# A change to a kernel

A Trainium2 kernel in raw Bass for eight cores. Each change is traced through the code before it is run; then its result is given, and at the end why.

## The inputs

From the reference program:

~~~python
D_MODEL = 1024
BATCH = 8
SEQ = 4096
DEPTH = 1
D_ATTN = D_MODEL // 2
D_LRU = D_MODEL - D_ATTN
DIFF_HEAD_DIM = 64
N_DIFF_HEADS = D_ATTN // (2 * DIFF_HEAD_DIM)
DIFF_V_DIM = 2 * DIFF_HEAD_DIM
Q_BLOCK = 128
NUM_BUCKETS = 32
MAX_DISTANCE = 128
LRU_BLOCKS = 8
LRU_BLOCK_DIM = D_LRU // LRU_BLOCKS
CONV_WIDTH = 4
LRU_C = 8.0
D_FF = int(math.ceil(D_MODEL * 8 / 3 / 256) * 256)
D_IN = 3 * D_ATTN + 2 * D_LRU
NORM_EPS = 1e-6
def setup_inputs(seed: int = 0) -> dict:
    key = jax.random.key(seed)
    ks = jax.random.split(key, 24)
    f32 = jnp.float32
    def nrm(k, shape, scale):
        return jax.random.normal(k, shape, f32) * scale
    def gain(k, shape):
        return 1.0 + 0.05 * jax.random.normal(k, shape, f32)
    u = jax.random.uniform(ks[13], (DEPTH, 2, D_LRU), f32, 0.9, 0.999)
    a0 = u ** (1.0 / LRU_C)
    lru_lambda = jnp.log(a0) - jnp.log1p(-a0)
    return {
        "x": jax.random.normal(ks[0], (BATCH, SEQ, D_MODEL), f32),
        "attn_norm_g": gain(ks[1], (DEPTH, D_MODEL)),
        "w_in": nrm(ks[2], (DEPTH, D_MODEL, D_IN), D_MODEL ** -0.5),
        "lambda_q1": nrm(ks[3], (DEPTH, DIFF_HEAD_DIM), 0.1),
        "lambda_k1": nrm(ks[4], (DEPTH, DIFF_HEAD_DIM), 0.1),
        "lambda_q2": nrm(ks[5], (DEPTH, DIFF_HEAD_DIM), 0.1),
        "lambda_k2": nrm(ks[6], (DEPTH, DIFF_HEAD_DIM), 0.1),
        "subln_g": gain(ks[7], (DEPTH, DIFF_V_DIM)),
        "rel_bias": nrm(ks[8], (NUM_BUCKETS, N_DIFF_HEADS), 0.5),
        "conv_w": nrm(ks[9], (DEPTH, CONV_WIDTH, D_LRU), CONV_WIDTH ** -0.5),
        "conv_b": nrm(ks[10], (DEPTH, D_LRU), 0.01),
        "w_rg": nrm(ks[11], (DEPTH, 2, LRU_BLOCKS, LRU_BLOCK_DIM, LRU_BLOCK_DIM), LRU_BLOCK_DIM ** -0.5),
        "b_rg": nrm(ks[12], (DEPTH, 2, D_LRU), 0.01),
        "w_ig": nrm(ks[14], (DEPTH, 2, LRU_BLOCKS, LRU_BLOCK_DIM, LRU_BLOCK_DIM), LRU_BLOCK_DIM ** -0.5),
        "b_ig": nrm(ks[15], (DEPTH, 2, D_LRU), 0.01),
        "lru_lambda": lru_lambda,
        "w_out": nrm(ks[16], (DEPTH, D_MODEL, D_MODEL), D_MODEL ** -0.5),
        "ffn_norm_g": gain(ks[17], (DEPTH, D_MODEL)),
        "w_gate": nrm(ks[18], (DEPTH, D_MODEL, D_FF), D_MODEL ** -0.5),
        "w_up": nrm(ks[19], (DEPTH, D_MODEL, D_FF), D_MODEL ** -0.5),
        "w_down": nrm(ks[20], (DEPTH, D_FF, D_MODEL), D_FF ** -0.5),
        "final_norm_g": gain(ks[21], (D_MODEL,)),
    }
~~~

## The kernel

This version passes the check below. Parts that the changes do not touch are left out, as marked.

~~~python
import math
import contextlib
import numpy as np
import ml_dtypes
import concourse.bass as bass
import concourse.mybir as mybir
from concourse.bass_utils import run_bass_kernel_spmd
F32 = mybir.dt.float32
BF16 = mybir.dt.bfloat16
ALU = mybir.AluOpType
AF = mybir.ActivationFunctionType
AXX = mybir.AxisListType.X
P = 128
T = 4096
D = 1024
NT = T // P
TB = 512
NB = T // TB
DC = D // P
D_IN = 2560
D_FF = 2816
FC = D_FF // P
NH = 4
EPS = 1e-6
LAMBDA_INIT = 0.8 - 0.6 * math.exp(-0.3 * 0)
GV_LEN = 1280
STRIP_W = 1153
PC_G1, PC_G2, PC_CW, PC_CB, PC_BR, PC_BI, PC_LL, PC_SG = 0, 8, 16, 32, 36, 44, 52, 60
CC_NLAM, CC_SG, CC_CS, CC_CS2 = 0, 1, 2, 10
UNITS = [(h, qb) for qb in range(NB - 1, -1, -1) for h in range(NH)]
NU = len(UNITS)
NSTEP = NU * NT
NPT = 6
LAG = 3
VW = 130
OCOLS = 3 * 129
OUT = [(w, s) for w in range(2) for s in range(4)]
def is_near(g):
    u, kt = divmod(g, NT)
    delta = kt * P - UNITS[u][1] * TB
    return -218 < delta < 602
NEAR_BEFORE = [0]
for _g in range(NSTEP):
    NEAR_BEFORE.append(NEAR_BEFORE[-1] + (1 if is_near(_g) else 0))
def close_at(u):
    qb = UNITS[u + 1][1]
    return 1 if qb >= 2 else (7 if qb == 0 else 11)
class Chain:
    def __init__(self, sem):
        self.sem = sem
        self.n = 0
    def link(self, ins):
        self.n += 1
        ins.then_inc(self.sem, 1)
        return self.n
class Kern:
    pass
def dram_tensors(k, nc):
    def din(name, shape, dt=F32):
        return nc.dram_tensor(name, list(shape), dt, kind="ExternalInput").ap()
    def scratch(name, shape, dt=BF16):
        return nc.dram_tensor(name, list(shape), dt, kind="Internal").ap()
# ... lines 63 to 75 left out
    k.out_d = nc.dram_tensor("out", [T, D], F32, kind="ExternalOutput").ap()
# ... lines 77 to 85 left out
    k.gv_t = nc.dram_tensor("gv_scr", [NH, GV_LEN], F32, kind="Internal")
# ... lines 87 to 91 left out
COLS = {"X": 1536, "V": 1024, "K": 512, "G": 2048, "Q": 0}
def pool_consts(k, pool):
    pool.memset(k.hal[:], 0.0).then_inc(k.s_zero, 1)
    for i in range(2):
        pool.memset(k.XR[i][:, TB + 3:TB + 4], 0.0).then_inc(k.s_zero, 1)
    for what in "XVKG":
        c0 = COLS[what]
        pool.dma_start(out=k.w_in[:, :, c0:c0 + 512], in_=k.w_in_v[:, :, c0:c0 + 512]).then_inc(k.d_win[what], 16)
    pool.dma_start(out=k.wbd[:], in_=k.wbd_d).then_inc(k.d_wbd, 16)
    pool.dma_start(out=k.w_in[:, :, 0:512], in_=k.w_in_v[:, :, 0:512]).then_inc(k.d_win["Q"], 16)
    pool.memset(k.Vt[:, :, :, P:P + 1], 1.0)
def load_x(k, sp, t):
    if t >= XT:
        sp.wait_ge(k.s_nb, t - XT + 1)
    sp.dma_start(out=k.xt[t % XT][:], in_=k.x_d[t * P:(t + 1) * P, :]).then_inc(k.d_xt[t % XT], 16)
def sp_consts(k, sp):
    load_x(k, sp, 0)
    sp.dma_start(out=k.prm[:], in_=k.prm_d).then_inc(k.d_prm, 16)
    sp.dma_start(out=k.ident[:], in_=k.ident_d).then_inc(k.d_prm, 16)
    for t in range(1, 4):
        load_x(k, sp, t)
    sp.dma_start(out=k.lamv, in_=k.lamv_d).then_inc(k.d_lam, 16)
    for t in range(4, 8):
        load_x(k, sp, t)
    sp.wait_ge(k.s_gv, 3)
    sp.dma_start(out=k.gv_t.ap(), in_=k.gv_sb).then_inc(k.d_gv, 16)
def gv_cols(n):
    return min(512, GV_LEN - n * 512)
def gv_bank(k, n):
    return k.pj[3][0:NH, :] if n == 2 else k.pzt[0:NH, n, :]
def pe_consts(k, pe):
    pe.wait_ge(k.d_rel, 32)
    for n in range(3):
        m = pe.matmul(gv_bank(k, n)[:, 0:gv_cols(n)], lhsT=k.relb[:], rhs=k.oh[:, n * 512:n * 512 + gv_cols(n)], start=True, stop=True)
    m.then_inc(k.s_gvm, 1)
# ... lines 127 to 149 left out
DVE_CONSTS = 8
def act_loads(k, act):
    act.dma_start(out=k.relb[:], in_=k.relb_d).then_inc(k.d_rel, 16)
    act.dma_start(out=k.oh, in_=k.oh_d).then_inc(k.d_rel, 16)
def act_consts(k, act):
    act.wait_ge(k.d_prm, 32)
    act.activation(out=k.tmpc[:, 4:12], in_=k.prm[:, PC_LL:PC_LL + 8], func=AF.Exp, scale=-1.0).then_inc(k.s_act0, 1)
    act.wait_ge(k.s_act0, 1)
    act.activation(out=k.tmpc[:, 4:12], in_=k.tmpc[:, 4:12], func=AF.Ln, bias=1.0).then_inc(k.s_act0, 1)
    act.wait_ge(k.s_dve0, 4)
    act.activation(out=k.tmpc[:, 2:4], in_=k.tmpc[:, 0:2], func=AF.Exp).then_inc(k.s_act0, 1)
XT = 4
RING = 3
GROUPS = [(w, c) for w, cs in (("X", (0, 1)), ("V", (0, 1)), ("X", (2, 3)), ("V", (2, 3)), ("K", (0, 1, 2, 3)),
                               ("G", (0, 1, 2, 3)), ("Q", (0, 1, 2, 3))) for c in cs]
NG = len(GROUPS)
def group(i, what, c):
    return NG * i + GROUPS.index((what, c))
def bank(k, what, c):
    return k.pj[GROUPS.index((what, c)) % 4]
def width(i):
    return TB + 1 if i == NB - 1 else TB
def first(i):
    return 1 if i == 0 else 0
def tokens(i):
    return slice(i * TB - 1 + first(i), i * TB - 1 + width(i))
TURN_AFTER = (5, 8, 10, 12)
def wait_kept(k, pe, i, what, c):
    pe.wait_ge({"X": k.s_xev, "V": k.s_vk, "K": k.s_kk, "G": k.s_gk, "Q": k.s_qk}[what], 4 * i + c + 1)
# ... lines 179 to 200 left out
def pool_front(k, pool):
    def gated(m, d):
        W = width(m // 4)
        pool.wait_ge(k.s_ri, 4 * m + 2 * d + 2)
        I = k.I[:, m % 4, d, 0:W]
        pool.tensor_tensor(out=I, in0=I, in1=k.XC[:, m % 4, 0:W], op=ALU.mult).then_inc(k.s_ix, 1)
    for m in range(4 * NB):
        for d in range(2):
            gated(m, d)
        if 2 <= m < 2 + 2 * FRONT_CASTS and m % 2 == 0:
            cast(k, pool, (m - 2) // 2)
def pe_front(k, pe):
    def turn(t):
        pe.wait_ge(k.s_nb, t + 1)
        if t >= 2:
            pe.wait_ge(k.s_nT, t - 1)
        for j in range(DC):
            m = pe.transpose(out=k.ptr[t % 2][:, j, :], in_=k.nb[t % 2][:, j * P:(j + 1) * P], identity=k.ident[:])
        m.then_inc(k.s_tr, 1)
    def project(i, what, c, j0=0, n=DC):
        if j0 == 0:
            wait_group(i, what, c)
# ... lines 223 to 233 left out
    def wait_group(i, what, c):
        g = GROUPS.index((what, c))
        if g >= 4:
            wait_kept(k, pe, i, *GROUPS[g - 4])
        elif i:
            wait_kept(k, pe, i - 1, *GROUPS[NG + g - 4])
        if i == 0 and c == 0:
            pe.wait_ge(k.d_win[what], 16)
        if i == 0 and g == 3:
            pe.wait_ge(k.s_gv, 3)
    def gate(i, r):
# ... lines 245 to 252 left out
        else:
            pe.wait_ge(k.s_ri, max(q - 1, 16 * i))
            pe.matmul(k.pzt[:, 2 * (q % 2), :], lhsT=w, rhs=k.XCb[:, c, 0:TB], start=True, stop=True)
            g = pe.matmul(k.pzt[:, 2 * (q % 2) + 1, 0:1], lhsT=w, rhs=k.XCb[:, c, TB:TB + 1], start=True, stop=True)
# ... lines 257 to 274 left out
def act_front(k, act):
    own = Chain(k.s_st)
    squared = {}
    def square(t):
        act.wait_ge(k.d_xt[t % XT], 16 * (t // XT + 1))
        if t >= 2:
            act.wait_ge(k.s_tr, t - 1 if t < 4 else 4 * (t // 4))
            act.wait_ge(own.sem, squared[t - 2])
        squared[t] = own.link(act.activation(out=k.nb[t % 2][:], in_=k.xt[t % XT][:], func=AF.Square, accum_out=k.stat[:, t:t + 1]))
    def rstd(t, n):
        act.wait_ge(own.sem, own.n)
        own.link(act.activation(out=k.stat[:, NT + t:NT + t + n], in_=k.stat[:, t:t + n], func=AF.Ln, scale=1.0 / D, bias=EPS))
        act.wait_ge(own.sem, own.n)
        act.activation(out=k.stat[:, 2 * NT + t:2 * NT + t + n], in_=k.stat[:, NT + t:NT + t + n], func=AF.Exp,
                       scale=-0.5).then_inc(k.s_rstd, 1)
    def keep_v(i, c):
        act.wait_ge(k.s_pj, group(i, "V", c) + 1)
        act.copy(out=k.Vt[:, 4 * i + c, :, 0:P], in_=bank(k, "V", c)[:].rearrange("p (h d) -> p h d", h=NH)).then_inc(k.s_vk, 1)
    def keep_g(i, c):
        act.wait_ge(k.s_pj, group(i, "G", c) + 1)
        if i:
            act.wait_ge(k.d_st[c], 32 * i)
        act.activation(out=k.st[c][:], in_=bank(k, "G", c)[:], func=AF.Gelu_apprx_tanh).then_inc(k.s_gk, 1)
    def sigmoid(i, r):
        c, d, typ = r // 4, r % 4 // 2, r % 2
# ... lines 300 to 310 left out
    def decay(m):
        b, c = divmod(m, 4)
        W = width(b)
# ... lines 314 to 327 left out
    def root(m):
        U = k.U[:, m % RING, :, 0:width(m // 4)]
        act.wait_ge(k.s_sq, 2 * (m + 1))
        act.activation(out=U, in_=U, func=AF.Ln, scale=-1.0, bias=1.0).then_inc(k.s_ln, 1)
        act.wait_ge(k.s_ln, m + 1)
        act.activation(out=U, in_=U, func=AF.Exp, scale=0.5).then_inc(k.s_le, 1)
# ... lines 334 to 365 left out
def dve_front(k, dve):
    own = Chain(k.s_lru)
    def scale(t):
        dve.wait_ge(k.s_rstd, t + 1 if t < 4 else 4 + t // 4)
        if t >= 2:
            dve.wait_ge(k.s_tr, t - 1)
        dve.tensor_scalar(out=k.nb[t % 2][:], in0=k.xt[t % XT][:], scalar1=k.stat[:, 2 * NT + t:2 * NT + t + 1], scalar2=None,
                          op0=ALU.mult).then_inc(k.s_nb, 1)
    def keep_turned(t):
        i, s = divmod(t, 4)
        dve.wait_ge(k.s_tr, t + 1)
        if i >= 2 and s == 0:
            dve.wait_ge(k.s_pj, NG * (i - 1))
        dve.tensor_tensor(out=k.nT[i % 2][:, :, s * P:(s + 1) * P], in0=k.ptr[t % 2][:],
                          in1=k.prm[:, PC_G1:PC_G1 + DC].unsqueeze(2).to_broadcast([P, DC, P]), op=ALU.mult).then_inc(k.s_nT, 1)
    def keep_x(i, c):
        X = k.XR[c % 2]
        dve.wait_ge(k.s_xc, 4 * i + c - 1) if 4 * i + c >= 2 else dve.wait_ge(k.s_zero, 3)
        if 4 * i + c >= 2:
            dve.wait_ge(own.sem, own.n)
        own.link(dve.tensor_copy(out=X[:, 0:3], in_=k.hal[:, c, :]))
        dve.wait_ge(k.s_pj, group(i, "X", c) + 1)
        dve.tensor_copy(out=X[:, 3:TB + 3], in_=bank(k, "X", c)[:]).then_inc(k.s_xev, 1)
    def conv(i, c):
        m = 4 * i + c
        W = width(i)
        X, XC = k.XR[c % 2], k.XC[:, c, 0:W]
# ... lines 393 to 407 left out
    def cast(i, c):
        m = 4 * i + c
        W = width(i)
        dve.wait_ge(k.s_xc, m + 1)
        if i:
            dve.wait_ge(k.s_g, 4 * (m - 3))
        dve.tensor_copy(out=k.XCb[:, c, 0:W], in_=k.XC[:, c, 0:W]).then_inc(k.s_xcb, 1)
    def scan(m):
        b, c = divmod(m, 4)
        W, cols = width(b), slice(first(b), width(b))
        U = k.U[:, m % RING, :, 0:W]
# ... lines 419 to 424 left out
        H = k.U[:, m % RING, 0, cols]
        dve.tensor_tensor_scan(out=H, data0=k.A[:, m % RING, 0, cols], data1=H, initial=k.carry[:, c:c + 1] if b else 0.0,
                               op0=ALU.mult, op1=ALU.add).then_inc(k.s_scan, 1)
    def carry(m):
        b, c = divmod(m, 4)
        W = width(b)
        dve.wait_ge(k.s_scan, m + 1)
        dve.tensor_copy(out=k.carry[:, c:c + 1], in_=k.U[:, m % RING, 0, W - 1:W]).then_inc(k.s_car, 1)
    def keep_k(i, c):
        dve.wait_ge(k.s_pj, group(i, "K", c) + 1)
        dve.tensor_copy(out=k.kT[:, c, i * TB:(i + 1) * TB], in_=bank(k, "K", c)[:]).then_inc(k.s_kk, 1)
    def keep_q(i, c):
        dve.wait_ge(k.s_pj, group(i, "Q", c) + 1)
        dve.wait_ge(k.d_st[c], 32 * i + 16)
        dve.tensor_scalar(out=k.st[c][:], in0=bank(k, "Q", c)[:], scalar1=0.125, scalar2=None, op0=ALU.mult).then_inc(k.s_qk, 1)
    dve.wait_ge(k.d_prm, 32)
    for t in range(4):
# ... lines 442 to 446 left out
    for i in range(NB + 1):
# ... lines 448 to 487 left out
        for c in range(4):
            if i + 1 < NB:
                keep_turned(t0 + c)
            if i < NB:
                keep_q(i, c)
            if i + 1 < NB and c < 2:
                scale(t0 + c + 2)
CASTS = [("out", r) for r in range(DC)] + [("gate", r) for r in range(DC)] + [("up", r) for r in range(DC)] + \
        [("down", r) for r in range(FC)]
FRONT_CASTS = 13
CAST_STEPS = [26 + 9 * n for n in range(11)] + [128 + 4 * n for n in range(22)]
def cast(k, pool, n):
    what, r = CASTS[n]
    src, dst = {"out": (k.w_out_d, k.w_out_b), "gate": (k.w_gate_d, k.w_gate_b), "up": (k.w_up_d, k.w_up_b),
                "down": (k.w_down_d, k.w_down_b)}[what]
    done = k.d_cast_down[r >= F0[1]] if what == "down" else k.d_cast[what]
    pool.dma_start(out=dst[r * P:(r + 1) * P, :], in_=src[r * P:(r + 1) * P, :]).then_inc(done, 16)
FH = (12, 10)
F0 = (0, 12)
USES = []
# ... lines 508 to 514 left out
NUSE = len(USES)
LOADS = [("out", eh, n2) for n2 in range(2) for eh in range(2)]
# ... lines 517 to 519 left out
    LOADS += [("down", _h, _n2, _t) for _n2 in range(2) for _t in range(3)]
NLOAD = len(LOADS)
WR = 6
HR = 5
FILL = 1.08
MM, TP = 0.216, 0.058
def use(i, *what):
    return NUSE * i + USES.index(what)
def load(i, *what):
    return NLOAD * i + LOADS.index(what)
def close_step(u):
    base = NT * (u + 1)
    if u == NU - 1:
        return base + 3
    return base + (close_at(u) if u < NH else max(close_at(u), 3))
def norm_step(u):
    return close_step(u) + (6 if u < NH else 4)
def turn_step(u):
    return close_step(u) + (10 if u < NH else 5)
def turned_step(u):
    return turn_step(u) + 1
def start_step(i):
    s = turned_step(NH * (i + 1) - 1) + 1
    return s + s % 2
FFN_FROM = start_step(0)
def slot(k, g):
    return k.ps_f if g < FFN_FROM and g % 2 else k.ps_s
def block(i):
    return NB - 1 - i
def scan_step(k, u):
    s = NT * u + (24 if UNITS[u][1] < 4 else 12)
    i = u // NH
    return max(s, k.at[use(i - 2, "U", FC - 1)] + 1) if i >= 2 else s
def resume(program, g, due):
    while due is not None and due <= g:
        due = next(program, None)
    return due
def sp_weave(k, sp):
    def load_q(u):
        h, qb = UNITS[u]
        if u >= 2:
            sp.wait_ge(k.s_s, NT * (u - 1))
        sp.dma_start(out=k.q2[u % 2][:], in_=k.q_s[:, h, qb * TB:(qb + 1) * TB]).then_inc(k.d_q[u % 2], 16)
    def load_strip(h):
        src = bass.AP(tensor=k.gv_t, offset=h * GV_LEN, ap=[[1, P], [1, STRIP_W]])
        sp.dma_start(out=k.strip32[:, h, :], in_=src).then_inc(k.d_strip[h], 16)
    def load_lru(u):
        i, c = divmod(u, 4)
        blk = slice(block(i) * TB, (block(i) + 1) * TB)
        if u:
            sp.wait_ge(k.s_y, u)
        for dst, src in ((k.A2, k.a_s), (k.U2, k.u_s), (k.H2, k.h_s), (k.G2, k.g_s)):
            sp.dma_start(out=dst[:], in_=src[:, c, blk]).then_inc(k.d_lru, 16)
    def weights():
        for i in range(NB):
            for what in LOADS:
                n = load(i, *what)
                yield k.at[k.last[n - WR]] if n >= WR else (60 + 10 * n if n < 4 else 130)
                if i == 0 and what in (("out", 0, 0), ("gate", 0), ("up", 0)):
                    sp.wait_ge(k.d_cast[what[0]], 16 * DC)
                if i == 0 and what[0] == "down" and what[2:] == (0, 0):
                    sp.wait_ge(k.d_cast_down[what[1]], 16 * FH[what[1]])
                if n >= WR:
                    sp.wait_ge(k.s_ffn, k.last[n - WR] + 1)
                if what[0] == "out":
                    _, eh, n2 = what
                    src = k.w_out_v[:, 4 * eh:4 * eh + 4, n2 * 512:(n2 + 1) * 512]
                    dst = k.wr[n % WR][:].rearrange("p (e n) -> p e n", e=4)
                elif what[0] == "down":
                    _, h, n2, t = what
                    f0, f1 = F0[h] + 4 * t, min(F0[h] + 4 * t + 4, F0[h] + FH[h])
                    src = k.w_down_v[:, f0:f1, n2 * 512:(n2 + 1) * 512]
                    dst = k.wr[n % WR][:].rearrange("p (e n) -> p e n", e=4)[:, 0:f1 - f0, :]
                else:
                    src = (k.w_gate_v if what[0] == "gate" else k.w_up_v)[:, :, what[1] * 256:(what[1] + 1) * 256]
                    dst = k.wr[n % WR][:].rearrange("p (j n) -> p j n", j=DC)
                sp.dma_start(out=dst, in_=src).then_inc(k.d_w[n % WR], 16)
    def tiles():
        for t in range(4 * NB + HR):
            if t >= HR:
                i, s = divmod(t - HR, 4)
                r0 = block(i) * TB + s * P
                yield k.at[use(i, "D", 1, 1, s)] + 5
                sp.wait_ge(k.s_ot, t - HR + 1)
                sp.dma_start(out=k.out_d[r0:r0 + P, :], in_=k.hblk[t % HR][:]).then_inc(k.d_ot[t % HR], 16)
            if t < 4 * NB:
                i, s = divmod(t, 4)
                r0 = block(i) * TB + s * P
                if t >= HR:
                    yield k.at[use((t - HR) // 4, "D", 1, 1, (t - HR) % 4)] + 6
                    sp.wait_ge(k.d_ot[t % HR], 16 * (t // HR))
                else:
# ... lines 612 to 617 left out
    load_q(1)
    for h in range(1, NH):
        load_strip(h)
    for p in range(RING):
# ... lines 622 to 629 left out
    for g in range(k.end):
        u, kt = divmod(g, NT)
        if g < NSTEP:
            if kt == 0 and 2 <= u + 1 < NU:
                load_q(u + 1)
            if u + 1 < NU and g == scan_step(k, u) + 3:
                load_lru(u + 1)
        w_due = resume(w, g, w_due)
# ... lines 638 to 640 left out
def pool_weave(k, pool):
    def rstd_heads(u):
        pool.wait_ge(k.s_var, u + 1)
        if u:
            pool.wait_ge(k.s_on, u)
        pool.tensor_scalar(out=k.rs[:], in0=k.var[:], scalar1=P * EPS, scalar2=None, op0=ALU.add).then_inc(k.s_eps, 1)
        pool.wait_ge(k.s_eps, u + 2)
        pool.tensor_tensor(out=k.rs[:], in0=k.rs[:], in1=k.mhalf[:], op=ALU.pow).then_inc(k.s_rstdo, 1)
    def rstd_tile(c, squares):
        pool.wait_ge(k.s_sq2, squares)
        own.link(pool.tensor_tensor(out=k.rsf[:, c:c + 1], in0=k.stat2[:, 2 * c:2 * c + 1], in1=k.stat2[:, 2 * c + 1:2 * c + 2],
                                    op=ALU.add))
        pool.wait_ge(own.sem, own.n)
        own.link(pool.tensor_scalar(out=k.rsf[:, c:c + 1], in0=k.rsf[:, c:c + 1], scalar1=D * EPS, scalar2=None, op0=ALU.add))
        pool.wait_ge(own.sem, own.n)
        pool.tensor_tensor(out=k.rsf[:, c:c + 1], in0=k.rsf[:, c:c + 1], in1=k.mhalf[:, 0:1], op=ALU.pow).then_inc(k.s_rsf, 1)
    def norms():
        for i in range(NB):
            for s in range(4):
                yield k.at[use(i, "O", s, 1)] + (2 if s == 3 else 3)
                rstd_tile(s, 16 * i + 2 * s + 2)
            for s in range(4):
                yield k.at[use(i, "D", 1, 1, s)] + 3
                rstd_tile(4 + s, 16 * i + 12 + s + 1)
    own = Chain(k.s_psum)
    pool.memset(k.mhalf[:], -0.5).then_inc(k.s_eps, 1)
    n = norms()
    due = next(n)
    for g in range(k.end):
        if g in CAST_STEPS:
            pool.wait_ge(k.s_pv, g - LAG)
            cast(k, pool, FRONT_CASTS + CAST_STEPS.index(g))
        v = min(g // NT, NU) - 1
        if v >= 0 and g == close_step(v) + 3:
            rstd_heads(v)
        due = resume(n, g, due)
def out_region(k, r):
    return k.ps_o[:, r // 3, (r % 3) * 129:(r % 3) * 129 + 129]
def pe_weave(k, pe):
    def scores(g):
        u, kt = divmod(g, NT)
        h, _ = UNITS[u]
        if g > FFN_FROM:
            pe.wait_ge(k.s_p, g)
        elif g >= 2:
            pe.wait_ge(k.s_p, g - 1)
        if kt == 0:
            pe.wait_ge(k.d_q[u % 2], 16 * (u // 2 + 1))
        for w in range(2):
            rows = slice(w * 64, (w + 1) * 64)
            m = pe.matmul(slot(k, g)[:, w, :], lhsT=k.kT[rows, h, kt * P:(kt + 1) * P], rhs=k.q2[u % 2][rows, :],
                          start=True, stop=True)
        m.then_inc(k.s_s, 1)
    def values(g):
        u, kt = divmod(g, NT)
        h, _ = UNITS[u]
        if is_near(g):
            pe.wait_ge(k.s_mul, NEAR_BEFORE[g] + 1)
        else:
            pe.wait_ge(k.s_p, g + 1)
        for r, (w, s) in enumerate(OUT):
            if kt == 0 and r % 3 == 0:
                if u:
                    pe.wait_ge(k.s_oo, 3 * (u - 1) + r // 3 + 1)
            m = pe.matmul(out_region(k, r), lhsT=k.PT[g % NPT][:, w, s * P:(s + 1) * P], rhs=k.Vt[:, kt, h, 0:129],
                          start=(kt == 0 and r % 3 == 0), stop=(kt == NT - 1 and r in (2, 5, 7)))
        m.then_inc(k.s_pv, 1)
    def turn(u):
        pe.wait_ge(k.s_on, u + 1)
        if u:
            pe.wait_ge(k.s_mixa, u)
        for s in range(4):
            t = pe.transpose(out=k.ps_t[:, s, :], in_=k.on[:, s, :], identity=k.ident[:])
        t.then_inc(k.s_tro, 1)
    k.at, k.bank, k.last = {}, {}, {}
    newest = [None] * 4
    def open_bank(r):
        free = range(4 if k.step > NSTEP else 2)
        b = min(free, key=lambda n: -1 if newest[n] is None else newest[n])
        if newest[b] is not None:
            pe.wait_ge(k.s_free, newest[b] + 1)
        elif b < 2:
            pe.wait_ge(k.s_p, FFN_FROM)
        else:
            pe.wait_ge(k.s_p, NSTEP)
        newest[b] = r
        k.bank[r] = (k.ps_f if b < 2 else k.ps_s)[:, b % 2, :]
        return k.bank[r]
    def end_use(r, m):
        m.then_inc(k.s_ffn, 1)
        k.at[r] = k.step
    def slot_of(i, *what):
        n = load(i, *what)
        pe.wait_ge(k.d_w[n % WR], 16 * (n // WR + 1))
        return slot_now(i, *what)
    def slot_now(i, *what):
        n = load(i, *what)
        return k.wr[n % WR][:].rearrange("p (j n) -> p j n", j=DC if what[0] in ("gate", "up") else 4)
    def ffn(i):
        mix = k.mix[i % 2]
        def out_projection(s, n2):
            r = use(i, "O", s, n2)
            bank = open_bank(r)
            for e in range(DC):
                w = (slot_of if s == 0 and e % 4 == 0 else slot_now)(i, "out", e // 4, n2)
                m = pe.matmul(bank, lhsT=mix[:, e, s * P:(s + 1) * P], rhs=w[:, e % 4, :], start=(e == 0), stop=(e == DC - 1))
                if e == DC - 1:
                    end_use(r, m)
                yield MM
            for eh in range(2):
                k.last[load(i, "out", eh, n2)] = r
        def turn_norm(s):
            while k.step < k.at[use(i, "O", s, 1)] + (4 if s == 3 else 5):
                yield None
            r = use(i, "T", s)
            bank = open_bank(r).bitcast(BF16).rearrange("p (j q) -> p j q", j=DC)
            pe.wait_ge(k.s_nb2, 4 * i + s + 1)
            for j in range(DC):
                m = pe.transpose(out=bank[:, j, :], in_=k.nb2[s % 2][:, j * P:(j + 1) * P], identity=k.ident[:])
                if j == DC - 1:
                    end_use(r, m)
                yield TP
        def gate_up(what, load_what, f):
            r = use(i, what, f)
            bank = open_bank(r)
            w = (slot_of if f % 2 == 0 else slot_now)(i, load_what, f // 2)
            for j in range(DC):
                m = pe.matmul(bank, lhsT=w[:, j, f % 2 * P:(f % 2 + 1) * P], rhs=mix[:, j, :], start=(j == 0), stop=(j == DC - 1))
                if j == DC - 1:
                    end_use(r, m)
                yield MM
            k.last[load(i, load_what, f // 2)] = r
        def down(h, n2, s):
            r = use(i, "D", h, n2, s)
            bank = open_bank(r)
            for f in range(FH[h]):
                if s == 0 and n2 == 0:
                    pe.wait_ge(k.s_free, use(i, "U", F0[h] + f) + 1)
                w = (slot_of if s == 0 and f % 4 == 0 else slot_now)(i, "down", h, n2, f // 4)
                m = pe.matmul(bank, lhsT=k.actT[:, f, s * P:(s + 1) * P], rhs=w[:, f % 4, :], start=(f == 0), stop=(f == FH[h] - 1))
                if f == FH[h] - 1:
                    end_use(r, m)
                yield MM
            for t in range(3):
                k.last[load(i, "down", h, n2, t)] = r
        while k.step < start_step(i):
            yield None
        pe.wait_ge(k.s_mixa, NH * (i + 1))
        pe.wait_ge(k.s_y, 4 * (i + 1))
        for s in range(3):
            yield from out_projection(s, 0)
            yield from out_projection(s, 1)
        yield from turn_norm(0)
        yield from out_projection(3, 0)
        yield from out_projection(3, 1)
        for s in range(1, 4):
            yield from turn_norm(s)
        while k.step < k.at[use(i, "T", 3)] + 2:
            yield None
        pe.wait_ge(k.s_free, use(i, "T", 3) + 1)
        for h in range(2):
            for f in range(F0[h], F0[h] + FH[h]):
                yield from gate_up("G", "gate", f)
                yield from gate_up("U", "up", f)
            for n2 in range(2):
                for s in range(4):
                    yield from down(h, n2, s)
    def ffns():
        for i in range(NB):
            yield from ffn(i)
    def fill(due):
        while due > 0:
            cost = next(filler, 0)
            if cost == 0:
                k.over = True
                return 0
            if cost is None:
                return 0
            due -= cost
        return due
    filler = ffns()
    k.over, k.step, due = False, 0, 0.0
    while not k.over:
        g = k.step
        if g < NSTEP:
            scores(g)
        v = min(g // NT, NU) - 1
        if v >= 0 and g == turn_step(v):
            turn(v)
        due = fill(due + FILL)
        if LAG <= g < NSTEP + LAG:
            values(g - LAG)
        k.step += 1
    k.end = k.step + 10
def act_weave(k, act):
    own = Chain(k.s_sq2)
    def strip(h):
        act.wait_ge(k.s_farb, 2 * (h + 1))
        act.activation(out=k.strip32[:, h, :], in_=k.strip32[:, h, :], func=AF.Exp).then_inc(k.s_strip, 1)
    def exponentials(g):
# ... lines 841 to 843 left out
        if is_near(g):
            n = NEAR_BEFORE[g]
            if n >= 2:
                act.wait_ge(k.s_mul, n - 1)
            act.activation(out=k.P32[n % 2][:], in_=slot(k, g)[:], func=AF.Exp).then_inc(k.s_p, 1)
        else:
            if g >= NPT:
                act.wait_ge(k.s_pv, g - NPT + 1)
            side = 1 if kt * P > qb * TB else 0
            act.activation(out=k.PT[g % NPT][:], in_=slot(k, g)[:], func=AF.Exp,
                           bias=k.farb[:, h, side:side + 1]).then_inc(k.s_p, 1)
    def square(r, t, c):
        act.wait_ge(k.s_free, r + 1)
        if own.n:
            act.wait_ge(own.sem, own.n)
        n2 = c % 2
        own.link(act.activation(out=k.tg[:, n2, :], in_=k.hblk[t % HR][:, n2 * 512:(n2 + 1) * 512], func=AF.Square,
                                accum_out=k.stat2[:, c:c + 1]))
    def tanh(i, f):
        r = use(i, "G", f)
        act.wait_ge(k.s_ffn, r + 1)
        act.wait_ge(own.sem, own.n)
        if f >= 2:
            act.wait_ge(k.s_free, use(i, "U", f - 2) + 1)
        act.activation(out=k.tg[:, f % 2, :], in_=k.bank[r], func=AF.Tanh, scale=0.5).then_inc(k.s_tanh, 1)
    def ffns():
        for i in range(NB):
            for s in range(4):
                for n2 in range(2):
                    r = use(i, "O", s, n2)
                    yield k.at[r] + (1 if s == 3 else 2)
                    square(r, 4 * i + s, 2 * s + n2)
            for h in range(2):
                for f in range(F0[h], F0[h] + FH[h]):
                    yield k.at[use(i, "G", f)]
                    tanh(i, f)
            for n2 in range(2):
                for s in range(4):
                    r = use(i, "D", 1, n2, s)
                    yield k.at[r] + 2
                    square(r, 4 * i + s, 8 + 2 * s + n2)
    strip(0)
    a = ffns()
    due = next(a)
    for g in range(k.end):
        if g < NSTEP:
            exponentials(g)
            u, kt = divmod(g, NT)
            if kt == 20 and u + 1 < NH:
                strip(u + 1)
        due = resume(a, g, due)
def dve_weave(k, dve):
    own = Chain(k.s_close)
    def add_bias(g):
        u, kt = divmod(g, NT)
        h, qb = UNITS[u]
        J = kt * P - qb * TB + 640
        if u < NH:
            dve.wait_ge(k.s_strip, h + 1)
        dve.wait_ge(k.s_p, g + 1)
        if g >= NPT:
            dve.wait_ge(k.s_pv, g - NPT + 1)
        dve.tensor_tensor(out=k.PT[g % NPT][:], in0=k.P32[NEAR_BEFORE[g] % 2][:],
                          in1=k.strip32[:, h, J:J - TB:-1].unsqueeze(1).to_broadcast([P, 2, TB]),
                          op=ALU.mult).then_inc(k.s_mul, 1)
    def keep_output(u):
        dve.wait_ge(k.s_pv, NT * (u + 1))
        if own.n:
            dve.wait_ge(own.sem, own.n)
            dve.wait_ge(k.s_var, u)
        for bank in range(3):
            n = 3 if bank < 2 else 2
            dve.tensor_copy(out=k.oo[:, 3 * bank:3 * bank + n, :],
                            in_=k.ps_o[:, bank, 0:129 * n].rearrange("p (r d) -> p r d", r=n)).then_inc(k.s_oo, 1)
    def divide(u):
        dve.wait_ge(k.s_oo, 3 * (u + 1))
        own.link(dve.reciprocal(out=k.rz[:], in_=k.oo[:, :, P:P + 1]))
        dve.wait_ge(own.sem, own.n)
        own.link(dve.tensor_scalar(out=k.rz[:, 4:8, :], in0=k.rz[:, 4:8, :], scalar1=k.cst[:, CC_NLAM:CC_NLAM + 1],
                                   scalar2=None, op0=ALU.mult))
        dve.wait_ge(own.sem, own.n)
        own.link(dve.tensor_tensor(out=k.oo[:, :, 0:P], in0=k.oo[:, :, 0:P], in1=k.rz[:].to_broadcast([P, 8, P]), op=ALU.mult))
    def subtract(u):
        dve.wait_ge(own.sem, own.n)
        own.link(dve.tensor_tensor(out=k.diff[:], in0=k.oo[:, 0:4, 0:P], in1=k.oo[:, 4:8, 0:P], op=ALU.add))
        dve.wait_ge(own.sem, own.n)
        own.link(dve.tensor_tensor(out=k.oo[:, 0:4, 0:P], in0=k.diff[:], in1=k.diff[:], op=ALU.mult))
    def variance(u):
        dve.wait_ge(own.sem, own.n)
        dve.reduce_sum(out=k.var[:], in_=k.oo[:, 0:4, 0:P], axis=AXX).then_inc(k.s_var, 1)
    def normalize(u):
        dve.wait_ge(k.s_rstdo, u + 1)
        if u:
            dve.wait_ge(k.s_tro, u)
        dve.tensor_tensor(out=k.on[:], in0=k.diff[:], in1=k.rs[:].unsqueeze(2).to_broadcast([P, 4, P]),
                          op=ALU.mult).then_inc(k.s_on, 1)
    def mix_free(u):
        if u >= 2 * NH:
            dve.wait_ge(k.s_ffn, use(u // NH - 2, "U", FC - 1) + 1)
    def keep_turned(u):
        i, h = divmod(u, NH)
        mix_free(u)
        dve.wait_ge(k.s_tro, u + 1)
        dve.tensor_scalar(out=k.mix[i % 2][:, h, :], in0=k.ps_t[:].rearrange("p s q -> p (s q)"),
                          scalar1=k.cst[:, CC_SG:CC_SG + 1], scalar2=None, op0=ALU.mult).then_inc(k.s_mixa, 1)
    def far_bias(h):
        dve.wait_ge(k.d_strip[h], 16)
        for i, cc in enumerate((0, STRIP_W - 1)):
            dve.tensor_copy(out=k.farb[:, h, i:i + 1], in_=k.strip32[:, h, cc:cc + 1]).then_inc(k.s_farb, 1)
    def backward(u):
        i, c = divmod(u, 4)
        mix_free(u)
        dve.wait_ge(k.d_lru, 64 * (u + 1))
        if i:
            dve.wait_ge(k.s_car2, u - 3)
        dve.tensor_tensor_scan(out=k.U2[:, ::-1], data0=k.A2[:, ::-1], data1=k.U2[:, ::-1],
                               initial=k.carry2[:, c:c + 1] if i else 0.0, op0=ALU.mult, op1=ALU.add).then_inc(k.s_scan2, 1)
    def add_forward(u):
        c = u % 4
        dve.wait_ge(k.s_scan2, u + 1)
        dve.tensor_copy(out=k.carry2[:, c:c + 1], in_=k.U2[:, 0:1]).then_inc(k.s_car2, 1)
        dve.tensor_tensor(out=k.H2[:], in0=k.H2[:], in1=k.U2[:], op=ALU.add).then_inc(k.s_h2, 1)
    def gated(u):
        i, c = divmod(u, 4)
        dve.wait_ge(k.s_car2, u + 1)
        dve.wait_ge(k.s_h2, u + 1)
        dve.tensor_tensor(out=k.mix[i % 2][:, 4 + c, :], in0=k.H2[:], in1=k.G2[:], op=ALU.mult).then_inc(k.s_y, 1)
    def add_residual(r, t, n2):
        cols = slice(n2 * 512, (n2 + 1) * 512)
        dve.wait_ge(k.s_ffn, r + 1)
        dve.tensor_tensor(out=k.hblk[t % HR][:, cols], in0=k.hblk[t % HR][:, cols], in1=k.bank[r],
                          op=ALU.add).then_inc(k.s_free, 1)
    def scale(i, s):
        t = 4 * i + s
        dve.wait_ge(k.s_rsf, 8 * i + s + 1)
        if t >= 2:
            dve.wait_ge(k.s_ffn, use((t - 2) // 4, "T", (t - 2) % 4) + 1)
        dve.tensor_scalar(out=k.nb2[s % 2][:], in0=k.hblk[t % HR][:], scalar1=k.rsf[:, s:s + 1], scalar2=math.sqrt(D),
                          op0=ALU.mult, op1=ALU.mult).then_inc(k.s_nb2, 1)
    def keep_norm(i, s):
        r = use(i, "T", s)
        dve.wait_ge(k.s_ffn, r + 1)
        dve.tensor_tensor(out=k.mix[i % 2][:, :, s * P:(s + 1) * P],
                          in0=k.bank[r].bitcast(BF16).rearrange("p (j q) -> p j q", j=DC),
                          in1=k.prm[:, PC_G2:PC_G2 + DC].unsqueeze(2).to_broadcast([P, DC, P]), op=ALU.mult).then_inc(k.s_free, 1)
    def finish(i, s):
        t = 4 * i + s
        dve.wait_ge(k.s_rsf, 8 * i + 4 + s + 1)
        dve.wait_ge(k.s_gfin, 1)
        dve.scalar_tensor_tensor(out=k.hblk[t % HR][:], in0=k.hblk[t % HR][:], scalar=k.rsf[:, 4 + s:5 + s],
                                 in1=k.gfin[:], op0=ALU.mult, op1=ALU.mult).then_inc(k.s_ot, 1)
    def ffns():
        def out_tile(i, s, n2):
            t = 4 * i + s
            r = use(i, "O", s, n2)
            if n2 == 0:
                dve.wait_ge(k.d_h[t % HR], 16 * (t // HR + 1))
            add_residual(r, t, n2)
        yield 100
        dve.wait_ge(k.d_gfin, 16)
        dve.tensor_scalar(out=k.gfin[:], in0=k.gfin[:], scalar1=math.sqrt(D), scalar2=None, op0=ALU.mult).then_inc(k.s_gfin, 1)
        for i in range(NB):
            for s in range(4):
                for n2 in range(2):
                    yield k.at[use(i, "O", s, n2)]
                    out_tile(i, s, n2)
                if s:
                    yield k.at[use(i, "O", s - 1, 1)] + 4
                    scale(i, s - 1)
                if s == 2:
                    yield k.at[use(i, "T", 0)]
                    keep_norm(i, 0)
            for s in (1, 2):
                yield k.at[use(i, "T", s)]
                keep_norm(i, s)
            yield k.at[use(i, "O", 3, 1)] + 3
            scale(i, 3)
            yield k.at[use(i, "T", 3)]
            keep_norm(i, 3)
            for h in range(2):
                for f in range(F0[h], F0[h] + FH[h]):
                    r = use(i, "G", f)
                    yield k.at[r]
                    dve.wait_ge(k.s_tanh, FC * i + f + 1)
                    dve.scalar_tensor_tensor(out=k.tg[:, f % 2, :], in0=k.tg[:, f % 2, :], scalar=1.0, in1=k.bank[r],
                                             op0=ALU.add, op1=ALU.mult).then_inc(k.s_free, 1)
                    r = use(i, "U", f)
                    yield k.at[r]
                    dve.wait_ge(k.s_ffn, r + 1)
                    dve.wait_ge(k.s_free, r)
                    dve.scalar_tensor_tensor(out=k.actT[:, f - F0[h], :], in0=k.tg[:, f % 2, :], scalar=0.5, in1=k.bank[r],
                                             op0=ALU.mult, op1=ALU.mult).then_inc(k.s_free, 1)
                for n2 in range(2):
                    for s in range(4):
                        r = use(i, "D", h, n2, s)
                        yield k.at[r]
                        add_residual(r, 4 * i + s, n2)
                        if h == 1 and n2 == 1 and s:
                            yield k.at[use(i, "D", 1, 1, s - 1)] + 4
                            finish(i, s - 1)
            yield k.at[use(i, "D", 1, 1, 3)] + 4
            finish(i, 3)
    far_bias(0)
    d = ffns()
    due = next(d)
    for g in range(k.end):
        u, kt = divmod(g, NT)
        v = min(u, NU) - 1
        if g < NSTEP:
            if u == 0 and kt == 20:
                for h in range(1, NH):
                    far_bias(h)
            if g == scan_step(k, u):
                backward(u)
            elif g == scan_step(k, u) + 1:
                add_forward(u)
            elif g == scan_step(k, u) + 2:
                gated(u)
            if 0 <= v < NH and kt == 1:
                keep_output(v)
            if is_near(g):
                add_bias(g)
        if v >= 0:
            if g == close_step(v):
                divide(v)
            elif g == close_step(v) + 1:
                subtract(v)
            elif g == close_step(v) + 2:
                variance(v)
            elif g == norm_step(v):
                normalize(v)
            elif g == turned_step(v):
                keep_turned(v)
        due = resume(d, g, due)
        if v >= NH and g == NT * (v + 1) + 2:
            keep_output(v)
def build_nc():
    nc = bass.Bass("TRN2", target_bir_lowering=False)
    k = Kern()
    dram_tensors(k, nc)
    pe, act, dve, pool, sp = nc.tensor, nc.scalar, nc.vector, nc.gpsimd, nc.sync
    es = contextlib.ExitStack()
    with es:
        def sem(name):
            return es.enter_context(nc.semaphore(name))
        def left(st, name, shape, dt=F32):
            return st.enter_context(nc.sbuf_tensor("sb_" + name, list(shape), dt, side="left"))
        def right(st, name, shape, dt=F32):
            return st.enter_context(nc.sbuf_tensor("sb_" + name, list(shape), dt, side="right"))
        def psum(st, name, shape, dt=F32):
            return st.enter_context(nc.psum_tensor("ps_" + name, list(shape), dt))
# ... lines 1095 to 1109 left out
        k.d_st = [sem("d_st%d" % i) for i in range(4)]
        k.d_q, k.d_strip = [sem("d_q%d" % i) for i in range(2)], [sem("d_strip%d" % i) for i in range(NH)]
        k.d_lru = sem("d_lru")
        k.s_strip, k.s_scan2, k.s_car2, k.s_h2, k.s_y = sem("strip"), sem("scan2"), sem("carry2"), sem("h2"), sem("y_lru")
        k.s_farb, k.s_s, k.s_p, k.s_pv, k.s_mul = sem("far_bias"), sem("scores"), sem("exponentials"), sem("values"), sem("biased")
        k.s_oo, k.s_close, k.s_var, k.s_eps = sem("oo"), sem("close"), sem("variance"), sem("var_eps")
        k.s_rstdo, k.s_on, k.s_tro, k.s_mixa = sem("rstd_o"), sem("on"), sem("turned"), sem("mixA")
        k.d_gfin, k.s_gfin = sem("d_gfin"), sem("gfin")
        k.d_h, k.d_ot = [sem("d_h%d" % i) for i in range(HR)], [sem("d_ot%d" % i) for i in range(HR)]
        k.d_w = [sem("d_w%d" % i) for i in range(WR)]
        k.s_ffn, k.s_free, k.s_tanh, k.s_nb2, k.s_ot = sem("ffn"), sem("free"), sem("tanh"), sem("nb2"), sem("ot")
        k.s_sq2, k.s_psum, k.s_rsf = sem("squares"), sem("pool_sum"), sem("rstd_f")
        k.prm = left(es, "prm", [P, 64])
        k.ident = left(es, "ident", [P, P], BF16)
        k.cst = left(es, "cst", [P, 48])
        st_kv = contextlib.ExitStack()
        k.kT = left(st_kv, "kT", [P, NH, T], BF16)
        k.Vt = left(st_kv, "Vt", [P, NT, NH, VW], BF16)
        with contextlib.ExitStack() as st:
            k.wbd = right(st, "wbd", [P, 16, P], BF16)
            k.w_in = right(st, "w_in", [P, DC, D_IN], BF16)
            k.xt = [right(st, "xt%d" % i, [P, D]) for i in range(XT)]
            k.nb = [right(st, "nb%d" % i, [P, D], BF16) for i in range(2)]
            k.nT = [right(st, "nT%d" % i, [P, DC, TB], BF16) for i in range(2)]
            k.st = [right(st, "st%d" % i, [P, TB], BF16) for i in range(4)]
            k.stat = right(st, "stat", [P, 3 * NT])
# ... lines 1136 to 1146 left out
            k.oh = k.XC[0:32].rearrange("p a b -> p (a b)")[:, 0:GV_LEN]
            k.gv_sb = k.A[0:NH].rearrange("p a b c -> p (a b c)")[:, 0:GV_LEN]
            k.lamv = k.U[:, 0, 0, 0:256]
            k.tmpl = k.U[:, 0, 0, 256:320]
            k.pj = [psum(st, "pj%d" % i, [P, TB]) for i in range(4)]
            k.pzt = psum(st, "pzt", [P, 4, TB])
            k.ptr = [k.pzt[:, 2 + i, :].bitcast(BF16).rearrange("p (j q) -> p j q", j=DC) for i in range(2)]
            pool_consts(k, pool)
            sp_consts(k, sp)
# ... lines 1156 to 1162 left out
        with st_kv, contextlib.ExitStack() as st:
            k.strip32 = left(st, "strip32", [P, NH, STRIP_W])
            k.farb = left(st, "farb", [P, NH, 2])
            k.q2 = [right(st, "q2_%d" % i, [P, TB], BF16) for i in range(2)]
            k.mix = [right(st, "mix%d" % i, [P, DC, TB], BF16) for i in range(2)]
            k.PT = [right(st, "PT%d" % i, [P, 2, TB], BF16) for i in range(NPT)]
            k.P32 = [right(st, "P32_%d" % i, [P, 2, TB]) for i in range(2)]
# ... lines 1170 to 1172 left out
            k.on = right(st, "on", [P, 4, P], BF16)
            k.var = right(st, "var", [P, 4])
            k.rs = right(st, "rs", [P, 4])
            k.mhalf = right(st, "mhalf", [P, 4])
            k.A2, k.U2, k.H2 = (right(st, n, [P, TB]) for n in ("A2", "U2", "H2"))
            k.G2 = right(st, "G2", [P, TB], BF16)
            k.carry2 = right(st, "carry2", [P, 4])
            k.hblk = [right(st, "hblk%d" % i, [P, D]) for i in range(HR)]
            k.nb2 = [right(st, "nb2_%d" % i, [P, D], BF16) for i in range(2)]
            k.actT = right(st, "actT", [P, FH[0], TB], BF16)
            k.wr = [right(st, "wr%d" % i, [P, 2048], BF16) for i in range(WR)]
            k.tg = right(st, "tg", [P, 2, TB])
            k.stat2 = right(st, "stat2", [P, 16])
            k.rsf = right(st, "rsf", [P, 8])
            k.gfin = right(st, "gfin", [P, D])
            k.ps_s = psum(st, "s", [P, 2, TB])
            k.ps_f = psum(st, "f", [P, 2, TB])
            k.ps_o = psum(st, "o", [P, 3, TB])
            k.ps_t = psum(st, "t", [P, 4, P], BF16)
            pe_weave(k, pe)
            sp_weave(k, sp)
            pool_weave(k, pool)
            act_weave(k, act)
            dve_weave(k, dve)
    return nc
def t5_bucket_np(rel):
    half = 16
    ret = np.where(rel > 0, half, 0)
    n = np.abs(rel)
    max_exact = half // 2
    nf = np.maximum(n, 1).astype(np.float32)
    large = max_exact + (np.log(nf / max_exact) / math.log(128 / max_exact) * (half - max_exact)).astype(np.int32)
    large = np.minimum(large, half - 1)
    return ret + np.where(n < max_exact, n, large)
def host_constants():
    m = np.arange(GV_LEN)
    bucket = t5_bucket_np(m - 640)
    oh = np.zeros((32, GV_LEN), np.float32)
    oh[bucket, m] = 1.0
    ident = np.eye(P, dtype=np.float32).astype(ml_dtypes.bfloat16)
    return oh, ident
def pack_inputs(inp):
    f = np.float32
    prm = np.zeros((P, 64), f)
    prm[:, 0:8] = inp["attn_norm_g"][0].reshape(DC, P).T
    prm[:, 8:16] = inp["ffn_norm_g"][0].reshape(DC, P).T
    cw = inp["conv_w"][0]
    prm[:, 16:32] = cw.reshape(4, 4, P).transpose(2, 1, 0).reshape(P, 16)
# ... lines 1221 to 1225 left out
    lamv = np.zeros((P, 256), f)
    lamv[:, 0:64] = inp["lambda_q1"][0][None]
    lamv[:, 64:128] = inp["lambda_k1"][0][None]
    lamv[:, 128:192] = inp["lambda_q2"][0][None]
    lamv[:, 192:256] = inp["lambda_k2"][0][None]
    gfin = np.ascontiguousarray(np.broadcast_to(inp["final_norm_g"][None, :], (P, D))).astype(f)
    wbd = np.zeros((P, 16, P), f)
    for d in range(2):
# ... lines 1234 to 1262 left out
~~~

## The check

Each version is built for the chip and then run in the instruction-level simulator with its race detector on. The run must end, and the outputs must be finite and agree with the reference within bounds. A version can fail by a data race, a semaphore race, a deadlock, NaN or inf, wrong values, a read of memory that it has not written, or a refusal by the build. The simulator fills memory that was never written with NaN and refuses most reads of bytes that still belong to an earlier tile. The race detector takes semaphore waits and drains, with what follows from them, as order. Queue order serves between TensorE's matmuls and transposes, except in the row-tile case below; on another engine it does not order a compute instruction's write after an earlier compute instruction's read, whatever the distance. It also counts as data races, when nothing orders them, two engines on one PSUM bank and 32-partition quadrant, reads included; two matmuls from different row tiles of one tiling mode into one bank and quadrant; and two Pool instructions in which different Q7 cores both read or both write the same 16 partitions, the cores being counted from each operand's start partition. A wait on an engine's compute instruction covers its earlier compute instructions. Most reads of SBUF or PSUM bytes last written under another tensor's name are refused, padding included.

## Change 1, to the kernel above

~~~diff
--- before.py
+++ after.py
@@ -535,7 +535,7 @@
 def norm_step(u):
     return close_step(u) + (6 if u < NH else 4)
 def turn_step(u):
-    return close_step(u) + (10 if u < NH else 5)
+    return close_step(u) + (10 if u < NH else 6)
 def turned_step(u):
     return turn_step(u) + 1
 def start_step(i):
@@ -543,7 +543,7 @@
     return s + s % 2
 FFN_FROM = start_step(0)
 def slot(k, g):
-    return k.ps_f if g < FFN_FROM and g % 2 else k.ps_s
+    return k.ps_f if k.in_f[g] else k.ps_s
 def block(i):
     return NB - 1 - i
 def scan_step(k, u):
@@ -680,10 +680,14 @@
     def scores(g):
         u, kt = divmod(g, NT)
         h, _ = UNITS[u]
-        if g > FFN_FROM:
-            pe.wait_ge(k.s_p, g)
-        elif g >= 2:
-            pe.wait_ge(k.s_p, g - 1)
+        spare = g < FFN_FROM or k.spare_from <= g < k.spare_to
+        k.in_f[g] = spare and g > 0 and not k.in_f[g - 1]
+        if k.in_f[g] and newest[0] is not None:
+            pe.wait_ge(k.s_free, max(newest[0], newest[1]) + 1)
+        before = last_scores[k.in_f[g]]
+        if before is not None:
+            pe.wait_ge(k.s_p, before + 1)
+        last_scores[k.in_f[g]] = g
         if kt == 0:
             pe.wait_ge(k.d_q[u % 2], 16 * (u // 2 + 1))
         for w in range(2):
@@ -709,19 +713,25 @@
         pe.wait_ge(k.s_on, u + 1)
         if u:
             pe.wait_ge(k.s_mixa, u)
+        if k.turned_norm is not None:
+            pe.wait_ge(k.s_free, k.turned_norm + 1)
+        k.turns = u + 1
         for s in range(4):
             t = pe.transpose(out=k.ps_t[:, s, :], in_=k.on[:, s, :], identity=k.ident[:])
         t.then_inc(k.s_tro, 1)
-    k.at, k.bank, k.last = {}, {}, {}
+    k.at, k.bank, k.last, k.in_f = {}, {}, {}, {}
+    k.spare_from, k.spare_to = 0, 0
+    k.turned_norm, k.turns = None, 0
+    last_scores = {False: None, True: None}
     newest = [None] * 4
     def open_bank(r):
         free = range(4 if k.step > NSTEP else 2)
         b = min(free, key=lambda n: -1 if newest[n] is None else newest[n])
         if newest[b] is not None:
             pe.wait_ge(k.s_free, newest[b] + 1)
-        elif b < 2:
-            pe.wait_ge(k.s_p, FFN_FROM)
-        else:
+        if b < 2 and last_scores[True] is not None:
+            pe.wait_ge(k.s_p, last_scores[True] + 1)
+        elif b >= 2:
             pe.wait_ge(k.s_p, NSTEP)
         newest[b] = r
         k.bank[r] = (k.ps_f if b < 2 else k.ps_s)[:, b % 2, :]
@@ -750,10 +760,14 @@
             for eh in range(2):
                 k.last[load(i, "out", eh, n2)] = r
         def turn_norm(s):
-            while k.step < k.at[use(i, "O", s, 1)] + (4 if s == 3 else 5):
+            while k.step < k.at[use(i, "O", s, 1)] + (7 if s == 3 else 5):
                 yield None
             r = use(i, "T", s)
-            bank = open_bank(r).bitcast(BF16).rearrange("p (j q) -> p j q", j=DC)
+            bank = k.bank[r] = k.ps_t
+            pe.wait_ge(k.s_mixa, k.turns)
+            if k.turned_norm is not None:
+                pe.wait_ge(k.s_free, k.turned_norm + 1)
+            k.turned_norm = r
             pe.wait_ge(k.s_nb2, 4 * i + s + 1)
             for j in range(DC):
                 m = pe.transpose(out=bank[:, j, :], in_=k.nb2[s % 2][:, j * P:(j + 1) * P], identity=k.ident[:])
@@ -793,9 +807,11 @@
         yield from turn_norm(0)
         yield from out_projection(3, 0)
         yield from out_projection(3, 1)
+        k.spare_from, k.spare_to = k.step + 1, NSTEP
         for s in range(1, 4):
             yield from turn_norm(s)
-        while k.step < k.at[use(i, "T", 3)] + 2:
+        k.spare_to = k.at[use(i, "T", 3)] + 2
+        while k.step < k.spare_to:
             yield None
         pe.wait_ge(k.s_free, use(i, "T", 3) + 1)
         for h in range(2):
@@ -944,7 +960,7 @@
         i, h = divmod(u, NH)
         mix_free(u)
         dve.wait_ge(k.s_tro, u + 1)
-        dve.tensor_scalar(out=k.mix[i % 2][:, h, :], in0=k.ps_t[:].rearrange("p s q -> p (s q)"),
+        dve.tensor_scalar(out=k.mix[i % 2][:, h, :], in0=k.ps_t[:, 0:4, :].rearrange("p s q -> p (s q)"),
                           scalar1=k.cst[:, CC_SG:CC_SG + 1], scalar2=None, op0=ALU.mult).then_inc(k.s_mixa, 1)
     def far_bias(h):
         dve.wait_ge(k.d_strip[h], 16)
@@ -984,7 +1000,7 @@
         r = use(i, "T", s)
         dve.wait_ge(k.s_ffn, r + 1)
         dve.tensor_tensor(out=k.mix[i % 2][:, :, s * P:(s + 1) * P],
-                          in0=k.bank[r].bitcast(BF16).rearrange("p (j q) -> p j q", j=DC),
+                          in0=k.bank[r][:],
                           in1=k.prm[:, PC_G2:PC_G2 + DC].unsqueeze(2).to_broadcast([P, DC, P]), op=ALU.mult).then_inc(k.s_free, 1)
     def finish(i, s):
         t = 4 * i + s
@@ -1016,7 +1032,7 @@
             for s in (1, 2):
                 yield k.at[use(i, "T", s)]
                 keep_norm(i, s)
-            yield k.at[use(i, "O", 3, 1)] + 3
+            yield k.at[use(i, "O", 3, 1)] + 5
             scale(i, 3)
             yield k.at[use(i, "T", 3)]
             keep_norm(i, 3)
@@ -1188,7 +1204,7 @@
             k.ps_s = psum(st, "s", [P, 2, TB])
             k.ps_f = psum(st, "f", [P, 2, TB])
             k.ps_o = psum(st, "o", [P, 3, TB])
-            k.ps_t = psum(st, "t", [P, 4, P], BF16)
+            k.ps_t = psum(st, "t", [P, DC, P], BF16)
             pe_weave(k, pe)
             sp_weave(k, sp)
             pool_weave(k, pool)
~~~

### Trace

1. The hunks, in diff order.
- `turn_step`: +6 instead of +5 for u ≥ 4, so `turned_step` and `start_step` move too.
- `slot` and `scores`: `k.in_f[g]` picks `ps_f` or `ps_s`; waits now use `last_scores` and `newest`.
- `turn`: a wait on `s_free` for the last T use, and a count `k.turns`.
- `open_bank`: for b < 2 it waits on `s_p` for the last scores in `ps_f`.
- `turn_norm`: uses `ps_t` instead of a free bank; tile 3 starts 7 steps after its O use instead of 4.
- `ffn`: sets `spare_from` and `spare_to`.
- DVE: `keep_turned` reads `ps_t[:, 0:4, :]`, `keep_norm` reads `ps_t`, `scale(i, 3)` is due at +5.
- `ps_t`: [P, 8, 128] BF16.

2. PSUM space. `ps_t` takes 8·128·2 = 2048 bytes, exactly one bank. With `ps_s` 2, `ps_f` 2 and `ps_o` 3, eight banks are used. It fits. The BF16 transposes are unit step with even runs, which the Trainium skill's PSUM page says land at their own addresses.

3. Are the two users of `ps_t` ordered? `turn` waits `s_free` ≥ `turned_norm + 1`, so the last `keep_norm` has read. `turn_norm` waits `s_mixa` ≥ `k.turns`, so the last `keep_turned` has read, and also waits for the previous T. Closed for races. A wait cycle would need T in the same step as a turn. T uses of block 0 run at steps 151 to 162 and turns are at 139 and 169; block 1 has T at 279 to 289 and turns at 265 and 297. Those do not meet.

4. Does a scores write into `ps_f` in the spare window meet an FFN reader? It waits `s_free` for `max(newest[0], newest[1]) + 1`, which covers the DVE adds of O(3,0) and O(3,1). On the way back, `open_bank` waits `s_p` ≥ `last_scores[True] + 1`. In `ps_s`, `before` is the previous scores there, and its exponential is waited for. Before step 142 the alternation is by parity, as it was. Closed.

5. The later T3 lengthens each FFN block, so the schedule has to be run. `FILL` 1.08 is five `MM` of 0.216 per step. `start_step(0)`: u = 3 closes at 129, turns at 139, is turned at 140; 141 rounds to 142.
Block 0 from step 142: the 48 MMs of O0 to O2 end at 151, T0 at 151, O(3,1) at 155, T1 at 155, T2 at 156, T3 at 155 + 7 = 162, `spare_to` 164. Gate, up and down are 352 + 176 = 528 MMs, 105 full steps and 3 MMs, so D(1,1,3) ends at step 269.
`start_step(1)`: u = 7 closes at 259, turns 265, turned 266; 267 rounds to 268. At 269 that is already past, so block 1 begins in the same `fill`, with 2 MMs in step 269. With the old numbers T3 was at 159 and the end at 266, against a start of 266.

6. Suspicion: with no gap between blocks, can PE need a bank that DVE frees only in a later step? DVE's program after D(1,1,3) is `yield k.at[use(i, "D", 1, 1, 3)] + 4`, then `finish(i, 3)`, and only then the next block's O(0,0) `add_residual`. So O(0,0) is freed in DVE step 273. On PE, only two banks are free before NSTEP, so O(1,0) reuses O(0,0)'s bank. Its first MM is number 16: step 269 issues MMs 0-1, 270 issues 2-6, 271 issues 7-11, 272 issues 12-16. PE therefore stops in step 272 on `s_free`, ahead of scores(273).
Does DVE need scores(273) first? Only if `is_near(273)`: u = 8, kt = 17, qb = 5, delta = 2176 − 2560 = −384, not near. The scans sit at 268 to 270 and the turning at 266. Pool's `rstd_tile` is at 272 and ACT's square at 271, both free of scores(273). So the first join gets through.

7. The second join. Block 1: the 48 MMs of O0 to O2 end at 279, T0 at 279, O(3,1) at 282, T1 at 283, T2 at 284, T3 at 282 + 7 = 289, `spare_to` 291. The waiting `yield None` resets `due` to 0, so gate and up start clean at 291 and D(1,1,3) ends at 291 + 105 = 396.
`start_step(2)`: u = 11 closes at 387, turns 393, turned 394; 395 rounds to 396. Step 396 is not below it, so block 2 also begins in step 396: MMs 0-1 there, 2-6 in 397, 7-11 in 398, 12-16 in 399. Rounding can only add an MM to a step, so MM 16 is no later than 399.
PE in step 399 executes `pe.wait_ge(k.s_free, newest[b] + 1)` for O(0,0) of block 2, before scores(400).

8. DVE at that join: `finish(1, 3)` and then O(0,0)'s add are emitted by `resume` in step 396 + 4 = 400. Earlier in the same loop body stands `if is_near(g): add_bias(g)`. For g = 400: u = 12, kt = 16, qb = 4, delta = 2048 − 2048 = 0, which lies between −218 and 602. It is near.
So DVE first executes `dve.wait_ge(k.s_p, 401)`. That count is reached only by ACT's exponential of step 400, which takes scores(400) (its `s_s` wait is among the left-out lines of `exponentials`). Scores(400) is behind PE's stopped wait. PE waits for DVE's add, DVE waits for ACT, ACT waits for PE: a closed cycle. The waits stand in the instruction order of each queue, so nothing can pass them.

9. Did the version before avoid this? There block 1 starts at 266, O(3,1) is at 279, T3 at 283, gate at 285, the end at 390, and block 2 waits for step 394. `finish` at 394 then comes in the same step as the first MMs, before O(1,0) needs the bank. The gap that kept the join open is what the three added steps consume.

10. Other places, briefly. `scale(i, 3)` at +5 precedes T3 at +7. The order of `s_free` increments stays O0 to O2, T0, O3, T1 to T3. `k.bank[r][:]` is an 8 × 128 read matching its output. None of these fails.

11. Weighing: the accesses to `ps_t` and `ps_f` are ordered, so no race is found. The cycle of steps 7 and 8 follows from emission order, not timing, and is met on any schedule at step 399 of the weave. The forecast is a hang, with PE on `s_free`, DVE on `s_p` and ACT on the scores.

Verdict before the run: it deadlocks (chance of passing: 5 in 100).

### Result

The version deadlocked.

~~~text
DeadlockException: Deadlock detected!
simulate(): machine quiescent with 5 timeline(s) still parked — deadlock:
  Core 0: DVE waits for ACT, ACT waits for DVE.
  Core 0: DVE is stuck at I-31084 (EventSemaphore, just before kernel.py:922): exponentials (Sem175) is 400 and must be >= 401. ACT I-27394 (Activation, kernel.py:864) would add 1, but comes 5 instructions after I-27389, where ACT is stuck; 623 more instructions would add to it.
  Core 0: ACT is stuck at I-27389 (EventSemaphore, just before kernel.py:876): free (Sem205) is 144 and must be >= 145. DVE I-31092 (TensorTensor, kernel.py:990) would add 1, but comes 8 instructions after I-31084, where DVE is stuck; 431 more instructions would add to it.
  Core 0: PL is stuck at I-25534 (EventSemaphore, just before kernel.py:651): squares (Sem209) is 32 and must be >= 34. ACT I-27391 (Activation, kernel.py:876) would add 1, but comes 2 instructions after I-27389, where ACT is stuck; 95 more instructions would add to it.
  Core 0: SP is stuck at I-24647 (EventSemaphore, just before kernel.py:604): ot (Sem208) is 7 and must be >= 8. DVE I-31089 (TensorScalarPtr, kernel.py:1009) would add 1, but comes 5 instructions after I-31084, where DVE is stuck; 24 more instructions would add to it.
  Core 0: PE is stuck at I-11596 (EventSemaphore, just before kernel.py:756): free (Sem205) is 144 and must be >= 145. DVE I-31092 (TensorTensor, kernel.py:990) would add 1, but comes 8 instructions after I-31084, where DVE is stuck; 431 more instructions would add to it.
~~~

## Trying a fix

Steps 7 and 8 name the knot: DVE holds the add for `free` 145 behind `finish(1, 3)`, hence behind `add_bias(400)` and its wait for 401. The message closes it already between DVE and ACT, whose `square` also needs 145. The adds must not queue behind a later-due `finish`.

~~~diff
--- before.py
+++ after.py
@@ -1019,7 +1019,12 @@
         dve.wait_ge(k.d_gfin, 16)
         dve.tensor_scalar(out=k.gfin[:], in0=k.gfin[:], scalar1=math.sqrt(D), scalar2=None, op0=ALU.mult).then_inc(k.s_gfin, 1)
+        late = None
         for i in range(NB):
             for s in range(4):
                 for n2 in range(2):
+                    if late is not None and k.at[use(i, "O", s, n2)] >= late:
+                        yield late
+                        finish(i - 1, 3)
+                        late = None
                     yield k.at[use(i, "O", s, n2)]
                     out_tile(i, s, n2)
@@ -1058,6 +1063,7 @@
                             yield k.at[use(i, "D", 1, 1, s - 1)] + 4
                             finish(i, s - 1)
-            yield k.at[use(i, "D", 1, 1, 3)] + 4
-            finish(i, 3)
+            late = k.at[use(i, "D", 1, 1, 3)] + 4
+        yield late
+        finish(NB - 1, 3)
     far_bias(0)
     d = ffns()
~~~

O(0,0) of block 2 is now added by step 398, behind `finish(1, 2)` only, so ACT's square and PE's third bank get `free` 145 before step 400. `finish(1, 3)` keeps its due step and touches another `hblk` slot; the `s_free` order stays. PE's schedule is unchanged. The risk is a second fault in blocks 5 to 7, where blocks meet near 915 and 1042; T3 near 936 still precedes the turn at 941. Chance of passing: 85 in 100.

The patched version passed the check.

The run confirms that moving `finish` behind the adds due earlier removes the deadlock, and that the later joins hold in the simulator; the patched version was not run on a chip. The patch cures the fault. It adds no wait, keeps the change and gives up only the late `finish` standing ahead of up to two adds. "PE's third bank" is false: before `NSTEP` two banks are free, and O(1,0) reuses O(0,0)'s.

## Why change 1 failed

A wait holds every later instruction of its queue; the message shows this where it says "comes 8 instructions after I-31084, where DVE is stuck". In the passing kernel block 1 ended at 390 and block 2 started at 394, the step of `finish`, so the gap protected the same lines. The waits are the kernel's own, so a chip would hang too (not run); the Trainium skill's hang page names unsatisfiable waits as a cause.

The trace in hindsight. Steps 7 and 8 decided it: block 2 begins in step 396, and DVE's `add_bias(400)` precedes the add that frees O(0,0).

Step 8 is false in "DVE waits for ACT, ACT waits for PE": ACT is parked in `square` on `free` 145, which DVE must add; PE is parked on the same count. Step 11 repeats the error in "ACT on the scores".

Step 7 is false in "MMs 0-1 there, 2-6 in 397": ACT's place shows O(0,0) done by 397, so likely 0-2 in 396 and 3-7 in 397, from rounding. PE still stops in 399. Five subtractions of 0.216 from 1.08 leave a float just above 0, so the first step after `due` is reset issues six MMs; step 5's "105 full steps and 3 MMs" and step 6's "step 269 issues MMs 0-1" are off by one MM for the same reason, without changing the steps they end in. Step 7's "The 48 MMs of O0 to O2 end at 279" and "T2 at 284" are likely one step late as well: three MMs in 269 and five in each of 270 to 278 make 48, so T2 could go at 283. O(3,1) stays at 282 and T3 at 289, so nothing later moves.

Step 9 is false in "the three added steps consume": the end moves six, from 390 to 396, three per block.

Step 8's `s_s` wait rested on left-out lines. The first result confirms that the first join passes, and the patched version's run that the later ones do too.

To carry over. When a change lengthens a block in a hand-woven schedule, recompute each join between blocks, and check whether an engine's in-order program puts late work of the old block, behind a wait on another engine, ahead of the release that engine needs for the new block.
